# A change to a kernel

A Trainium2 kernel in Tile. Each change is traced through the code before it is run; then its result is given, and at the end why.

## The inputs

From the reference program:

~~~python
D_MODEL = 2048
BATCH = 1
SEQ = 256
DEPTH = 1
CHUNK = 64
Q_BLOCK = 128
D_PLE = 256
EPS = 1e-6
POOL_WIDTH = D_MODEL // 2
POOL_WINDOWS = (2, 4, 8, 16)
POOL_GROUPS = len(POOL_WINDOWS)
POOL_GROUP_WIDTH = POOL_WIDTH // POOL_GROUPS
V_HEAD = 128
MLA_HEADS = (D_MODEL // 2) // V_HEAD
MLA_WIDTH = MLA_HEADS * V_HEAD
QK_NOPE = 128
QK_ROPE = 64
QK_HEAD = QK_NOPE + QK_ROPE
Q_LORA = 512
KV_LORA = 512
ROPE_THETA = 10000.0
MIX_WIDTH = POOL_WIDTH + MLA_WIDTH
IN_COLS = POOL_WIDTH + Q_LORA + KV_LORA + QK_ROPE
PEER_HEADS = 8
PEER_NKEYS = 128
PEER_EXPERTS = PEER_NKEYS * PEER_NKEYS
PEER_DKEY = 256
PEER_HALF = PEER_DKEY // 2
PEER_TOPK = 16
PEER_TOK_BLOCK = 128
kernel_name = "hybrid_pool_mla_peer_ple"
_drawn_inputs = setup_inputs
def setup_inputs(seed: int = 0) -> dict:
    key = jax.random.key(seed)
    ks = jax.random.split(key, 24)
    f32 = jnp.float32
    def nrm(k, shape, scale):
        return jax.random.normal(k, shape, f32) * scale
    def gain(k, n):
        return 1.0 + 0.02 * jax.random.normal(k, (DEPTH, n), f32)
    x = jax.random.normal(ks[0], (BATCH, SEQ, D_MODEL), f32)
    p = jax.random.normal(ks[1], (DEPTH, BATCH, SEQ, D_PLE), f32)
    offs = jax.random.randint(ks[2], (BATCH, 1), 0, 4096, dtype=jnp.int32)
    positions = offs + jnp.arange(SEQ, dtype=jnp.int32)[None, :]
    return {
        "x": x,
        "p": p,
        "positions": positions,
        "mix_norm_gain": gain(ks[3], D_MODEL),
        "w_in": nrm(ks[4], (DEPTH, D_MODEL, IN_COLS), D_MODEL ** -0.5),
        "w_pool": nrm(ks[5], (DEPTH, POOL_GROUPS, POOL_GROUP_WIDTH, POOL_GROUP_WIDTH), POOL_GROUP_WIDTH ** -0.5),
        "pool_scale": 1.0 + 0.1 * jax.random.normal(ks[6], (DEPTH, POOL_WIDTH), f32),
        "q_lat_gain": gain(ks[7], Q_LORA),
        "kv_lat_gain": gain(ks[8], KV_LORA),
        "w_uq": nrm(ks[9], (DEPTH, Q_LORA, MLA_HEADS * QK_HEAD), Q_LORA ** -0.5),
        "w_ukv": nrm(ks[10], (DEPTH, KV_LORA, MLA_HEADS * (QK_NOPE + V_HEAD)), KV_LORA ** -0.5),
        "q_norm_gain": gain(ks[11], QK_HEAD),
        "k_norm_gain": gain(ks[12], QK_HEAD),
        "w_out": nrm(ks[13], (DEPTH, MIX_WIDTH, D_MODEL), MIX_WIDTH ** -0.5),
        "ffn_norm_gain": gain(ks[14], D_MODEL),
        "w_pq": nrm(ks[15], (DEPTH, D_MODEL, PEER_HEADS * PEER_DKEY), D_MODEL ** -0.5),
        "sub_k1": nrm(ks[16], (DEPTH, PEER_HEADS, PEER_NKEYS, PEER_HALF), PEER_HALF ** -0.5),
        "sub_k2": nrm(ks[17], (DEPTH, PEER_HEADS, PEER_NKEYS, PEER_HALF), PEER_HALF ** -0.5),
        "expert_u": nrm(ks[18], (DEPTH, PEER_EXPERTS, D_MODEL), D_MODEL ** -0.5),
        "expert_v": nrm(ks[19], (DEPTH, PEER_EXPERTS, D_MODEL), PEER_HEADS ** -0.5),
        "ple_norm_gain": gain(ks[20], D_MODEL),
        "w_ple_gate": nrm(ks[21], (DEPTH, D_MODEL, D_MODEL), D_MODEL ** -0.5),
        "w_ple_proj": nrm(ks[22], (DEPTH, D_PLE, D_MODEL), D_PLE ** -0.5),
    }
def setup_inputs(seed=0):
    import zlib
    import numpy as np
    out = dict(_drawn_inputs(seed))
    spreads = {}
    factors = {'mix_norm_gain': 3.13,
     'q_lat_gain': 8.0,
     'kv_lat_gain': 6.905,
     'q_norm_gain': 8.0,
     'k_norm_gain': 7.628,
     'ffn_norm_gain': 14.696,
     'ple_norm_gain': 64.0}
    for name, (base, spread) in spreads.items():
        noise = np.random.default_rng([zlib.crc32(name.encode()), seed]).standard_normal(out[name].shape)
        drawn = base * np.exp(spread * noise) if base else spread * noise
        out[name] = __import__('jax').numpy.asarray(drawn.astype(out[name].dtype))
    for name, factor in factors.items():
        out[name] = (out[name] * factor).astype(out[name].dtype)
    return out
~~~

## The kernel

This version passes the check below. Parts that the changes do not touch are left out, as marked.

~~~python
from collections import deque
import numpy as np
import concourse.bass as bass
import concourse.tile as tile
from concourse import mybir
F32 = mybir.dt.float32
F32R = mybir.dt.float32r
BF16 = mybir.dt.bfloat16
I32 = mybir.dt.int32
U32 = mybir.dt.uint32
AF = mybir.ActivationFunctionType
OP = mybir.AluOpType
AX = mybir.AxisListType
PSUM = bass.MemoryType.PSUM
DRAM = bass.MemoryType.DRAM
P = 128
T = 256
D = 2048
KT = D // P
EPS = 1e-6
NH = 8
NE = 128
TOPK = 16
NEG = -3.0e38
MASK = -1.0e30
CAPS = (33, 32, 32)
TILE0 = (0, CAPS[0], CAPS[0] + CAPS[1])
# ... lines 28 to 34 stand in the diff
    def __init__(self, nc, pool, units, loads=2, splits=2):
        self.nc, self.pool, self.units = nc, pool, units
        self.loads, self.splits = loads, splits
        self.raw = {}
        self.parts = [(u, i) for u, (_, cols, parts, _) in enumerate(units) for i in range(parts)]
        self.ready = deque()
        self.n_load = self.n_split = self.n_got = 0
        self.end = len(units)
    def load(self, upto):
        while self.n_load < min(upto + 1, self.end):
            src, cols, parts, by_part = self.units[self.n_load]
            if callable(src):
                self.raw[self.n_load] = src()
                self.n_load += 1
                continue
            raw = self.pool.tile([P, 2048], F32, name="raw", tag="raw")
            w = cols // parts
            if by_part:
                for i in range(parts):
                    self.nc.scalar.dma_start(raw[:, i * w:(i + 1) * w], src[:, i * w:(i + 1) * w])
            else:
                self.nc.sync.dma_start(raw[:, :cols], src)
            self.raw[self.n_load] = raw
            self.n_load += 1
    def split(self, upto):
        while self.n_split < min(upto + 1, len(self.parts)):
            u, i = self.parts[self.n_split]
            if u >= self.end:
                break
            self.load(u)
            _, cols, parts, _ = self.units[u]
            w = cols // parts
            r = self.raw[u][:, i * w:(i + 1) * w]
            hi = self.pool.tile([P, 1024], F32R, name="hi", tag="hi")
            lo = self.pool.tile([P, 1024], F32R, name="lo", tag="lo")
            self.nc.scalar.copy(hi[:, :w], r)
            self.nc.vector.tensor_tensor(lo[:, :w], r, hi[:, :w].bitcast(F32), op=OP.subtract)
            self.ready.append((hi[:, :w], lo[:, :w], w))
            self.n_split += 1
    def get(self):
        u, _ = self.parts[self.n_got]
        self.load(u + self.loads)
        self.split(self.n_got + self.splits)
        self.n_got += 1
        return self.ready.popleft()
def emit(tc, a):
    nc = tc.nc
    pe, act, dve, pool, sp = nc.tensor, nc.scalar, nc.vector, nc.gpsimd, nc.sync
    def f32(x):
        return x.bitcast(F32)
    def open_pool(**kw):
        cm = tc.tile_pool(bufs=1, **kw)
# ... lines 87 to 91 left out
    strm_cm = tc.tile_pool(name="stream", bufs=3)
    strm = strm_cm.__enter__()
    ps_cm = tc.tile_pool(name="ps", bufs=8, space=PSUM)
    psp = ps_cm.__enter__()
    dram_cm, dramp = open_pool(name="dram", space=DRAM)
    coefD = dramp.tile([ROWS + 1, T], F32, name="coefD")
    flag = const.tile([1, 1], I32, name="flag")
    s2_cm, s2 = open_pool(name="s2")
    def bank():
        return psp.tile([P, 512], F32, name="bank", tag="bank")
    units = []
    def unit(src, cols=2048, parts=2, by_part=False):
        units.append((src, cols, parts, by_part))
    for g in range(4):
        unit(a["w_in_q"][g], parts=4 if g == 0 else 2, by_part=g == 0)
    for c in range(2):
        for g in range(4):
            unit(a["w_in_kv"][c, g], 1152)
    for c in range(3):
        unit(a["w_uq"][c])
    for c in range(4):
        unit(a["w_ukv"][c])
    for c in range(2):
        for g in range(4):
            unit(a["w_in_p"][c, g])
    unit(a["w_pool"])
    for half in range(2):
        for n in range(4):
            for g in (2 * half, 2 * half + 1):
# ... lines 121 to 134 stand in the diff
        c = max(range(3), key=lambda c: (todo[c][1] - todo[c][0]) / total[c])
        order.append((c, todo[c][0]))
        todo[c][0] += 1
    order += [(2, CAPS[2] - 2), (2, CAPS[2] - 1)]
    for n in range(4):
        for g in range(4):
# ... lines 141 to 147 stand in the diff
            if side:
                side.popleft()()
    def flush():
        while side:
            side.popleft()()
    def mm3(ps, ah, al, bh, bl, start, stop):
        pe.matmul(ps, ah, bh, start=start, stop=False)
        pe.matmul(ps, ah, bl, start=False, stop=False)
        pe.matmul(ps, al, bh, start=False, stop=stop)
    def split_scaled(hi, lo, src, scale):
        act.activation(hi, src, AF.Copy, scale=scale)
        dve.scalar_tensor_tensor(lo, src, scale, f32(hi), op0=OP.mult, op1=OP.subtract)
    def split(hi, lo, src):
        act.copy(hi, src)
        dve.tensor_tensor(lo, src, f32(hi), op=OP.subtract)
    def evac_scaled(dst, ps, scale):
        act.activation(dst, ps, AF.Copy, scale=scale)
    def tok_mm(kts, n, lhs, psl, after=None, t_major=False):
        lh, ll = lhs
        kts = list(kts)
        i = 0
        part = 0
        while i < len(kts):
            wh, wl, w = feed.get()
# ... lines 172 to 174 left out
            order = [(j, t) for j in range(k) for t in range(2)]
            if t_major:
                order = [(j, t) for t in range(2) for j in range(k)]
            for j, t in order:
                kt = kts[i + j]
                ts = slice(t * P, (t + 1) * P)
                mm3(psl[t][:, :n], lh[:, kt, ts], ll[:, kt, ts], whv[:, j, :], wlv[:, j, :],
                    start=(i + j == 0), stop=(i + j == len(kts) - 1))
            i += k
            (after or hook)(*((part,) if after else ()))
            part += 1
    def feat_mm(bh, bl, ps, after):
        for i in range(2):
            wh, wl, _ = feed.get()
            whv = wh.rearrange("p (k n) -> p k n", n=P)
            wlv = wl.rearrange("p (k n) -> p k n", n=P)
            for j in range(8):
                kt = 8 * i + j
                mm3(ps[:, :T], whv[:, j, :], wlv[:, j, :], bh[:, kt, :], bl[:, kt, :],
                    start=(kt == 0), stop=(kt == KT - 1))
            if i == 0:
                after(0)
# ... lines 197 to 199 left out
    h = [fr.tile([P, D], F32, name=f"h{t}") for t in range(2)]
    f1_cm, f1 = open_pool(name="front1")
    gx = f1.tile([P, 64 + T], F32, name="gx", tag="qkr", bufs=2)
    sp.dma_start(gx, a["gains_x0"])
    warm = f1.tile([P, 512], F32, name="warm", tag="junk", bufs=2)[:, 0:8]
# ... lines 205 to 210 left out
    def load_x(g):
        xr = f1.tile([P, 4, T], F32, name="xr", tag="xr", bufs=2)
        if g == 0:
            sp.dma_start(xr[:, 1, :], a["xT"][:, 1, :])
            sp.dma_start(xr[:, 2:4, :], a["xT"][:, 2:4, :])
        else:
            sp.dma_start(xr, a["xT"][:, 4 * g:4 * g + 4, :])
        return xr
    def split_x(g, xr):
        for i in range(4):
            kt = 4 * g + i
            src = gx[:, 64:] if kt == 0 else xr[:, i, :]
            split_scaled(xH[:, kt, :], xL[:, kt, :], src, g_mix[:, kt:kt + 1])
    feed.load(0)
# ... lines 225 to 229 left out
    pool.affine_select(out=ident, in_=ident, compare_op=OP.not_equal, fill=1.0, base=0,
                       pattern=[[-1, P]], channel_multiplier=1)
    nhalf = const.tile([P, 8], F32, name="nhalf")
    pool.memset(nhalf, -0.5)
    def rsqrt_mean(dst, ss, n, tmp_pool):
        w = dst.shape[-1]
        v = tmp_pool.tile([P, 8], F32, name="rs_v", tag="rs_v", bufs=4)
        dve.tensor_scalar(v[:, :w], ss, 1.0 / n, EPS, op0=OP.mult, op1=OP.add)
        pool.tensor_tensor(dst, v[:, :w], nhalf[:, :w], op=OP.pow)
    zp = [f1.tile([P, 1024], F32, name=f"zp{t}", tag="zp", bufs=2) for t in range(2)]
# ... lines 240 to 243 left out
    def junk(n, dt=F32):
        return f1.tile([P, 512], F32, name="junk", tag="junk", bufs=2)[:, :n]
    def x_stats(t, q):
        act.activation(junk(512), h[t][:, 512 * q:512 * (q + 1)], AF.Square, accum_out=ssx[:, t, q:q + 1])
    psl = [bank(), bank()]
# ... lines 249 to 257 left out
    tok_mm(range(KT), 512, (xH, xL), psl, after=after_q)
    pos = f1.tile([P, 2], I32, name="pos")
    sp.dma_start(pos, a["pos"])
    invf = f1.tile([P, 32], F32, name="invf")
    sp.dma_start(invf, a["inv_freq"])
    qkg = f1.tile([P, 2, 64], F32, name="qkg")
    sp.dma_start(qkg, a["rope_gain"])
    qkn = f1.tile([P, 2], F32, name="qkn")
    sp.dma_start(qkn, a["nope_gain"])
    mrow = f1.tile([1, 2, P], BF16, name="mrow")
    pool.memset(mrow[:, 0, 0:64], 1.0)
    pool.memset(mrow[:, 0, 64:P], 0.0)
# ... lines 270 to 276 stand in the diff
    cL = s2.tile([P, 8, T], F32R, name="cL", tag="yL")
    ssl = f1.tile([P, 2, 2], F32, name="ssl")
    rl = f1.tile([P, 2, 2], F32, name="rl")
    sskr = f1.tile([P, 2], F32, name="sskr")
    zl = [f1.tile([P, 1024], F32, name=f"zl{t}", tag="xr", bufs=2) for t in range(2)]
    for t in range(2):
        act.copy(zl[t][:, 0:512], psl[t])
        sp.dma_start(h[t], a["x"][t * P:(t + 1) * P, :])
    def x_norm():
        for t in range(2):
            dve.tensor_reduce(ss1[:, t:t + 1], ssx[:, t, :], axis=AX.X, op=OP.add)
        rsqrt_mean(rstd1, ss1, D, f1)
# ... lines 289 to 291 left out
    def lat_norm(i):
        for _ in range(2):
            dve.tensor_tensor(ssl[:, :, i], ssl[:, :, i], rstd1, op=OP.mult)
        rsqrt_mean(rl[:, :, i], ssl[:, :, i], 512, f1)
        dve.tensor_tensor(rl[:, :, i], rl[:, :, i], rstd1, op=OP.mult)
    def lat_T(cb):
        pt = bank()
# ... lines 299 to 305 left out
    C2 = float(np.float32(np.round((2 * np.pi - C1) * 2 ** 21) / 2 ** 21))
    C3 = float(np.float32(2 * np.pi - C1 - C2))
    MAGIC = 12582912.0
    def tables(t):
# ... lines 310 to 312 left out
        dve.tensor_scalar(ang, invf, posf[:, t:t + 1], None, op0=OP.mult)
        n0 = f1.tile([P, 32], F32, name=f"n0{t}")
        dve.tensor_scalar(n0, ang, float(1.0 / (2 * np.pi)), MAGIC, op0=OP.mult, op1=OP.add)
        dve.tensor_scalar(n0, n0, MAGIC, None, op0=OP.subtract)
        for c in (C1, C2, C3):
            dve.scalar_tensor_tensor(ang, n0, -c, ang, op0=OP.mult, op1=OP.add)
# ... lines 319 to 321 left out
        dve.scalar_tensor_tensor(ang, ang, -1.0, ang, op0=OP.mult, op1=OP.max)
        dve.tensor_scalar(ang, ang, -1.0, float(np.pi / 2), op0=OP.mult, op1=OP.add)
        act.activation(sc[:, 0, :], ang, AF.Sin)
        sincos.append(sc)
    side.append(lambda: lat_stats(0))
    for cb in range(4):
        side.append(lambda cb=cb: lat_T(cb))
    side.append(lambda: tables(0))
    side.append(lambda: tables(1))
    for t in range(2):
        for q in (0, 2):
            side.append(lambda t=t, q=q: (x_stats(t, q), x_stats(t, q + 1)))
    side.append(x_norm)
    for c in range(2):
        psl = [bank(), bank()]
# ... lines 337 to 349 left out
        side.append(lambda cb=cb: lat_T(cb))
# ... lines 351 to 370 left out
    def rotary(dst, src, t, nh):
# ... lines 372 to 377 left out
        lo, hi = slice(0, 32), slice(32, 64)
# ... lines 379 to 409 left out
        side.extend([lambda t=t: q_stats(t, 0), lambda t=t: q_stats(t, 1), lambda t=t: q_norm(t),
                     lambda t=t: q_rot(t)])
# ... lines 412 to 417 left out
    def head_T(j, nope, which):
        dst, gcol, src, rsrc, rdst = ((qT, 0, q3s, qr, qrT), (kT, 1, kvs, kr, krT))[which]
# ... lines 420 to 432 left out
        side.extend([lambda t=t: k_stats(t, 0), lambda t=t: k_stats(t, 1), lambda t=t: k_norm(t),
                     lambda t=t: k_rot(t)])
# ... lines 435 to 445 left out
        dve.tensor_reduce(mx, s, axis=AX.X, op=OP.max)
# ... lines 447 to 483 left out
    def heads_out(j):
        po = bank()
        for i in range(2):
            hh = 2 * j + i
            pT = pTs.pop(i)
            v0, v1 = kvs[0][:, hh, 128:256], kvs[1][:, hh, 128:256]
# ... lines 490 to 506 left out
    for i in range(2):
        wh, wl, _ = feed.get()
        whv = wh.rearrange("p (g c d) -> p g c d", g=2, c=2)
        wlv = wl.rearrange("p (g c d) -> p g c d", g=2, c=2)
        for gg in range(2):
            for dt in range(2):
                pt = bank()
                for ct in range(2):
                    kb = 4 * i + 2 * gg + ct
                    ds = slice(dt * P, (dt + 1) * P)
# ... lines 517 to 520 left out
    def w_out_half(half, n, after=None):
# ... lines 522 to 539 left out
    iota = gt.tile([P, TOPK], F32, name="iota")
    pool.iota(iota, pattern=[[1, TOPK]], base=0, channel_multiplier=0,
              allow_small_or_imprecise_dtypes=True)
# ... lines 543 to 547 left out
    i2col = gt.tile([P, 1], F32, name="i2col")
    pool.iota(i2col, pattern=[[0, 1]], base=0, channel_multiplier=1, allow_small_or_imprecise_dtypes=True)
    iotab = gt.tile([P, P], BF16, name="iotab")
    pool.iota(iotab, pattern=[[1, P]], base=0, channel_multiplier=0,
              allow_small_or_imprecise_dtypes=True)
# ... lines 553 to 635 left out
    def lookup(t, half, h0):
        hs = slice(h0, h0 + 4)
        eq = sel.tile([P, 4 * TOPK, TOPK], F32, name="eq", tag="eq", bufs=1)
        sh = [P, 4 * TOPK, TOPK]
# ... lines 640 to 650 left out
        dve.tensor_reduce(sm, g, axis=AX.X, op=OP.add)
# ... lines 652 to 654 left out
    def slots_T(t):
# ... lines 656 to 658 left out
        ts = slice(t * P, (t + 1) * P)
# ... lines 660 to 689 left out
    for j in range(16):
        ps = bank()
# ... lines 692 to 698 left out
        qp = f2.tile([P, T], F32, name="qp", tag="qp", bufs=2)
# ... lines 700 to 709 left out
    st = {"tiles": 0, "groups": 0, "wk": None, "CB": None, "n_used": 0, "n_list": 0, "oh": deque(),
          "pace": 0.0, "vp": None, "asked": 0, "due": deque()}
    cms = {}
    onehots = {}
    def open_wk():
        close(sel_cm)
        cms["wk"], st["wk"] = open_pool(name="wk", side="right")
        cms["B"], pB = open_pool(name="actB", side="right")
        st["CB"] = pB.tile([P, 64, T], F32, name="CB")
    def pairs(x):
        return x.rearrange("p t (i c) -> p t i c", c=2)
    def group_hots(g):
        wk = st["wk"]
        onehots[g] = []
        sh = [P, 2, 64, 2]
        for u in range(2):
            tk = 4 * g + 2 * u
            oo = wk.tile([P, 4, 2, P], BF16, name="oo", tag="oo", bufs=3)
            m1 = wk.tile([P, 2, P], BF16, name="m1", tag="m1")
            cols = iotab.rearrange("p (i c) -> p i c", c=2)[:, None].to_broadcast(sh)
            dve.tensor_tensor(pairs(m1), cols, e1T[:, tk:tk + 2, None, :].to_broadcast(sh), op=OP.is_equal)
            dve.tensor_tensor(pairs(oo[:, 3]), cols, e2T[:, tk:tk + 2, None, :].to_broadcast(sh), op=OP.is_equal)
            for k in range(2):
                (pool if k else dve).tensor_tensor(pairs(oo[:, k]), pairs(m1),
                                                   gT[:, k, tk:tk + 2, None, :].to_broadcast(sh), op=OP.mult)
            for i in range(2):
                evac_scaled(oo[:, 2, i], m1[:, i], gT2[:, tk + i:tk + i + 1])
                onehots[g].append((oo[:, 3, i], [oo[:, k, i] for k in range(3)]))
    def group(g):
        pt = bank()
        for i, (o2, o1) in enumerate(onehots.pop(g)):
# ... lines 741 to 743 left out
        ts = slice(4 * g, 4 * g + 4)
        for C, base in ((CA, 0), (st["CB"], 64)):
            m = min(max(st["tiles"] - base, 0), 64)
            if m > 0:
                dve.tensor_tensor(C[:, 0:m, ts], pv[:, base:base + m, :], C[:, 0:m, ts], op=OP.mult)
            if m < 64:
                act.copy(C[:, m:64, ts], pv[:, base + m:base + 64, :])
        st["groups"] += 1
    def u_done(j, ps):
        C = CA if j < 64 else st["CB"]
        dst = C[:, j % 64, :]
        c = 4 * st["groups"]
        if c < T:
            act.activation(dst[:, c:], ps[:, c:T], AF.Gelu_apprx_tanh)
        if c > 0:
            tmp = st["wk"].tile([P, T], F32, name="gl", tag="gl")
# ... lines 760 to 778 stand in the diff
            apply_absolute_value=True))
        st["n_used"] = hi
    def open_vp():
        close(cms["A"])
        cms["V"], vp = open_pool(name="vp")
        st["vp"] = vp
        st["pr"] = vp.tile([P, 2 * T], F32, name="pr")
        sp.dma_start(st["pr"], a["pT"])
        vst["idx"] = [vp.tile([P, 2, NT], I32, name=f"idx{i}") for i in range(2)]
        ct = kept(512, "ct").bitcast(BF16)
        st["cb"] = ct[:, 0:3 * P].rearrange("p (c i) -> p c i", c=3)
        st["tot"] = ct[:, 3 * P:6 * P].rearrange("p (c i) -> p c i", c=3)
        st["ones"], st["tri"] = ct[:, 6 * P:7 * P], ct[:, 7 * P:8 * P]
        pool.memset(st["cb"], 0.0)
        pool.memset(st["ones"], 1.0)
# ... lines 794 to 800 stand in the diff
        m = st["used"][:, :, lo:hi]
        cf = ring([P, 2, P], F32, "cf")
        st["cf"] = [cf[:, 0, :w], m[:, 0], m[:, 1]]
        st["pos"] = cf[:, 1, :w]
        dve.tensor_scalar(m, m, 0.0, None, op0=OP.is_gt)
        dve.tensor_tensor(cf[:, 0, :w], m[:, 0], m[:, 1], op=OP.mult)
        dve.tensor_tensor(m, m, cf[:, 0:1, :w].to_broadcast([P, 2, w]), op=OP.subtract)
        dve.tensor_copy(st["cb"][:, 0, lo:hi], cf[:, 0, :w])
        dve.tensor_copy(st["cb"][:, 1:3, lo:hi], m)
    def totals(s):
        tt = bank()
        for c in range(3):
            pe.matmul(tt[:, c * P:(c + 1) * P], st["cb"][:, c], st["ones"], start=True, stop=True)
        act.copy(st["tot"].rearrange("p a b -> p (a b)"), tt[:, :3 * P])
    def ranks(s):
        lo, hi = STAGES[s:s + 2]
        st["rank"] = bank()
        for c in range(3):
            r = st["rank"][:, c * P:c * P + hi - lo]
            pe.matmul(r, st["tri"], st["cb"][:, c, lo:hi], start=True, stop=False)
            pe.matmul(r, st["tot"][:, c], st["tri"][:, lo:hi], start=False, stop=True)
    def places(s):
        lo, hi = STAGES[s:s + 2]
        w = hi - lo
        pos = st["pos"]
        okt = ring([P, 2, P], F32, "ok")
        ok, tmp = okt[:, 0, :w], okt[:, 1, :w]
        for c in range(3):
            r = st["rank"][:, c * P:c * P + w]
            cf = st["cf"][c]
            dve.scalar_tensor_tensor(ok, r, CAPS[c] * P - 0.5, cf, op0=OP.is_lt, op1=OP.mult)
            if c == 1 and s == len(STAGES) - 2:
                dve.scalar_tensor_tensor(ok, r, EARLY * P - 0.5, ok, op0=OP.is_gt, op1=OP.mult)
            dve.tensor_tensor(cf, cf, ok, op=OP.subtract)
            dve.scalar_tensor_tensor(tmp if c else pos, r, TILE0[c] * P + 1.0, ok, op0=OP.add, op1=OP.mult)
            if c:
                dve.tensor_tensor(pos, pos, tmp, op=OP.add)
        dve.tensor_scalar(pos, pos, -1.0, None, op0=OP.add)
    def places2(s):
        lo, hi = STAGES[s:s + 2]
        w = hi - lo
        lt = ring([P, 2, P], I32, "lhi")
        lhi = lt[:, :, :w]
# ... lines 844 to 896 stand in the diff
        dve.tensor_copy(vst["idx"][i], rows)
    def set_flag():
        dve.tensor_reduce(over[:, 3:4], over[:, 0:3], axis=AX.X, op=OP.max)
# ... lines 900 to 917 stand in the diff
        vst["n"] += 1
        pool.indirect_dma_start(out=raw, out_offset=None, in_=a["V"],
# ... lines 920 to 925 stand in the diff
        while st["pace"] >= 1.0:
            hook()
            st["pace"] -= 1.0
    for j in range(NE):
        ps = bank()
        if j == 0:
            def after_u0(part):
                key_scores(15)
# ... lines 934 to 936 left out
            CA = pA.tile([P, 64, T], F32, name="CA")
            for t in range(2):
                side.append(lambda t=t: decode(t))
                for half in range(2):
                    for h0 in (0, 4):
                        side.append(lambda t=t, half=half, h0=h0: lookup(t, half, h0))
                side.append(lambda t=t: gates(t))
                side.append(lambda t=t: slots_T(t))
            side.append(open_wk)
            side.append(lambda: group_hots(0))
            for g in range(64):
                side.append(lambda g=g: group(g))
                if g + 1 < 64:
                    side.append(lambda g=g: group_hots(g + 1))
        else:
            feat_mm(xnH, xnL, ps, u_hook)
        u_done(j, ps)
        if st["groups"] == 64:
            while st["asked"] < 120 and st["asked"] + 8 <= j + 1:
                for b in range(2):
                    side.append(lambda lo=st["asked"], b=b: used(lo, lo + 8, b))
                st["asked"] += 8
                if st["asked"] in STAGES:
                    st["due"].append(STAGES.index(st["asked"]) - 1)
            if j % 2 == 0 and spans[0][1] + 2 <= st["tiles"]:
                write_coefs(sp)
            if st["vp"] is None and spans[0][0] >= 64 and st["n_used"] >= 64:
# ... lines 964 to 980 stand in the diff
    pL = vp.tile([P, 2, T], F32R, name="pL")
    split(pH.rearrange("p a b -> p (a b)"), pL.rearrange("p a b -> p (a b)"), st["pr"])
    def proj(n):
        psl = [bank(), bank()]
# ... lines 985 to 1018 stand in the diff
        h2 = [pl.tile([P, D], F32, name=f"h2{t}") for t in range(2)]
# ... lines 1020 to 1048 stand in the diff
            feed.load(held + 1)
    def tail(acc, pl, h2, filler):
        sse = pl.tile([P, 2, 4], F32, name="sse")
        ss3 = pl.tile([P, 2], F32, name="ss3")
        rstd3 = pl.tile([P, 2], F32, name="rstd3")
        gH = s2.tile([P, KT, T], F32R, name="gH", tag="yH")
        gL = s2.tile([P, KT, T], F32R, name="gL", tag="yL")
        def add_values(n):
            for t in range(2):
                hs = h2[t][:, 512 * n:512 * (n + 1)]
                dve.tensor_tensor(hs, acc[t][n], hs, op=OP.add)
        def h2_stats(n):
            for t in range(2):
                jk = pl.tile([P, 512], F32, name="junk3", tag="junk3", bufs=2)
                act.activation(jk, h2[t][:, 512 * n:512 * (n + 1)], AF.Square, accum_out=sse[:, t, n:n + 1])
        def h2_T(n):
            for half in range(2):
                pt = bank()
# ... lines 1067 to 1073 left out
        def rstd():
            for t in range(2):
                dve.tensor_reduce(ss3[:, t:t + 1], sse[:, t, :], axis=AX.X, op=OP.add)
            rsqrt_mean(rstd3, ss3, D, pl)
# ... lines 1078 to 1084 left out
        for n in range(4):
            psl = [bank(), bank()]
            tok_mm(range(KT), 512, (gH, gL), psl, t_major=n == 3,
                   after=(lambda part: steps[part]()) if n == 0 else None)
            for t in range(2):
                for q in range(2 if n == 3 else 1):
                    w = 256 if n == 3 else 512
                    o = pl.tile([P, 512], F32, name="o", tag="o", bufs=4)[:, :w]
                    cs = slice(512 * n + w * q, 512 * n + w * (q + 1))
                    act.activation(o, psl[t][:, w * q:w * (q + 1)], AF.Sigmoid, scale=rstd3[:, t:t + 1])
                    dve.tensor_tensor(o, o, pp[t][:, cs], op=OP.mult)
                    dve.tensor_tensor(o, o, h2[t][:, cs], op=OP.add)
                    (sp if n == 3 and t == 1 and q == 1 else act).dma_start(a["out"][t * P:(t + 1) * P, cs], o)
    tail(acc, pl, h2, lambda: proj(3))
    close(e_cm)
    def all_values():
        fb_cm, fb = open_pool(name="fb", side="right")
        zero = fb.tile([P, 512], F32R, name="zero")
        wide = fb.tile([P, 512], F32, name="wide")
        pool.memset(wide, 0.0)
        act.copy(zero, wide)
        acc = [[bank() for _ in range(4)] for _ in range(2)]
        for t in range(2):
# ... lines 1108 to 1129 stand in the diff
        return fb_cm, fb, acc
    n_over = nc.values_load(flag, min_val=0, max_val=1 << 20)
    with tc.If(n_over > 0):
        fb_cm, fb, acc = all_values()
        h2 = load_h2(fb)
        again = []
        for n in range(4):
            for g in range(4):
                again.append((a["w_gate"][n, g], 2048, 2, False))
        feed.units, feed.parts = again, [(u, i) for u in range(16) for i in range(2)]
        feed.n_load = feed.n_split = feed.n_got = 0
        feed.raw = {}
        feed.end = len(again)
        tail(acc, fb, h2, lambda: None)
        close(fb_cm)
    close(cms["V"], cms["wk"], gt_cm, s2_cm, dram_cm, ps_cm, strm_cm, const_cm)
def _pool_matrix():
    m = np.zeros((4, T, T), np.float64)
    for g, w in enumerate(WINDOWS):
# ... lines 1149 to 1152 left out
    return np.ascontiguousarray(m.reshape(4, 2, P, T).transpose(2, 1, 0, 3), dtype=np.float32)
def _layout(inp):
# ... lines 1155 to 1159 left out
    def tok_units(w, n):
        k, m = w.shape
        return c(w.reshape(k // 512, 4, P, m // n, n).transpose(3, 0, 2, 1, 4).reshape(m // n, k // 512, P, 4 * n))
    d = {
# ... lines 1164 to 1167 left out
        "gains_x0": c(np.concatenate([
            col(i["mix_norm_gain"][0], 16), col(i["ffn_norm_gain"][0], 16), col(i["ple_norm_gain"][0], 16),
            col(i["q_lat_gain"][0], 4), col(i["kv_lat_gain"][0], 4), col(i["pool_scale"][0], 8), x.T[0:P]], axis=1)),
        "rope_gain": c(np.broadcast_to(np.stack([i["q_norm_gain"][0, 128:], i["k_norm_gain"][0, 128:]])[None],
                                       (P, 2, 64))),
        "nope_gain": c(np.stack([i["q_norm_gain"][0, :128], i["k_norm_gain"][0, :128]], axis=1)),
# ... lines 1174 to 1186 left out
        "U": c(i["expert_u"][0].reshape(NE, P, KT, P).transpose(0, 3, 2, 1).reshape(NE, P, 2048)),
# ... lines 1188 to 1192 left out
def kernel(**inputs):
# ... lines 1194 to 1198 left out
    for name, v in arrays.items():
        aps[name] = nc.dram_tensor(f"in_{name}", v.shape, mybir.dt.from_np(v.dtype), kind="ExternalInput").ap()
# ... lines 1201 to 1206 left out
~~~

## The check

Each version is built for the chip and then run in the instruction-level simulator with its race detector on. The run must end, and the outputs must be finite and agree with the reference within bounds. A version can fail by a data race, a semaphore race, a deadlock, NaN or inf, wrong values, a read of memory that it has not written, or a refusal by the build. The simulator fills memory that was never written with NaN and refuses most reads of bytes that still belong to an earlier tile. Tile gives a tile its slot at its first write; tiles of one tag take their slots in the order in which the code first writes them, while other ready work may be reordered; a deadlock over slots is found when the kernel is built.

## Change 1, to the kernel above

~~~diff
--- before.py
+++ after.py
@@ -28,7 +28,11 @@
 NT = sum(CAPS)
 ROWS = NE * P
 STAGES = (0, 96, 120, 128)
-EARLY = 6
+N0 = STAGES[1]
+EARLY = 14
+BETWEEN = 10
+START = 117
+NL = NT + NT % 2
 WINDOWS = (2, 4, 8, 16)
 ROPE_THETA = 10000.0
 class Feed:
@@ -121,14 +125,16 @@
                 unit(a["w_out"][n, g])
     for j in range(16):
         unit(a["w_pq"][j])
+    vst = {"n": 0}
+    order = [(1, i) for i in range(EARLY)]
     for j in range(NE):
         unit(a["U"][j])
+        if START <= j < START + BETWEEN:
+            unit(lambda t=order[j - START]: vst["load"](*t))
     for n in range(4):
         if n == 3:
             held = len(units)
         unit(a["w_proj"][n], 1024, 1)
-    vst = {"n": 0}
-    order = [(1, i) for i in range(EARLY)]
     todo = [[0, CAPS[0]], [EARLY, CAPS[1]], [0, CAPS[2] - 2]]
     total = [n - k for k, n in todo]
     while any(k < n for k, n in todo):
@@ -141,7 +147,7 @@
             unit(a["w_gate"][n, g])
     feed = Feed(nc, strm, units)
     feed.end = held
-    feed_v = Feed(nc, strm, [(lambda c=c, i=i: vst["load"](c, i), D, 2, False) for c, i in order], loads=3)
+    feed_v = Feed(nc, strm, [(lambda c=c, i=i: vst["load"](c, i), D, 2, False) for c, i in order[BETWEEN:]], loads=3)
     side = deque()
     def hook(n=1):
         for _ in range(n):
@@ -270,7 +276,7 @@
     pool.memset(mrow[:, 1, :], MASK)
     zrow = f1.tile([P, 512], F32, name="zrow", tag="junk", bufs=2)[0:1, :T]
     pool.memset(zrow, 0.0)
-    sp.dma_start(coefD[ROWS:ROWS + 1, :], zrow)
+    sp.dma_start(coefD[0:1, :], zrow)
     PT = f1.tile([P, 2, 4, T], F32, name="PT")
     sp.dma_start(PT, a["pool_mat"])
     cH = s2.tile([P, 8, T], F32R, name="cH", tag="yH")
@@ -760,19 +766,25 @@
             act.activation(tmp[:, :c], ps[:, :c], AF.Gelu_apprx_tanh)
             dve.tensor_tensor(dst[:, :c], tmp[:, :c], dst[:, :c], op=OP.mult)
         st["tiles"] += 1
-    coef_rows = coefD[0:ROWS, :].rearrange("(p i) t -> p i t", i=NE)
+    coef_rows = (coefD[1:1 + P * N0, :].rearrange("(p i) t -> p i t", i=N0),
+                 coefD[1 + P * N0:, :].rearrange("(p i) t -> p i t", i=NE - N0))
     spans = deque([(8 * i, 8 * i + 8) for i in range(15)] + [(120, 124), (124, 126), (126, 127), (127, 128)])
     def write_coefs(eng):
         lo, hi = spans.popleft()
         C, b = (CA, 0) if lo < 64 else (st["CB"], 64)
-        eng.dma_start(coef_rows[:, lo:hi, :], C[:, lo - b:hi - b, :])
+        rows, r = (coef_rows[0], 0) if lo < N0 else (coef_rows[1], N0)
+        eng.dma_start(rows[:, lo - r:hi - r, :], C[:, lo - b:hi - b, :])
     def kept(n, name):
         return st["wk"].tile([P, n], F32, name=name, tag="oo", bufs=3)
     def ring(shape, dt, name):
-        return st["vp"].tile(shape, dt, name=name, tag="lt", bufs=6)
+        return st["vp"].tile(shape, dt, name=name, tag="lt", bufs=3)
     def used(lo, hi, b):
         if "used" not in st:
-            st["used"] = kept(512, "used")[:, 0:2 * P].rearrange("p (b i) -> p b i", b=2)
+            ut = kept(512, "used")
+            st["used"] = ut[:, 0:2 * P].rearrange("p (b i) -> p b i", b=2)
+            st["k1"] = ut[:, 2 * P:3 * P].bitcast(BF16).rearrange("p (k c) -> p k c", c=2)
+            pool.iota(st["k1"], pattern=[[1, P], [0, 2]], base=1, channel_multiplier=0,
+                      allow_small_or_imprecise_dtypes=True)
         C, o = (CA, 0) if lo < 64 else (st["CB"], 64)
         tc.keep_in_program_order(dve.tensor_reduce(
             st["used"][:, b, lo:hi], C[:, lo - o:hi - o, b * P:(b + 1) * P], axis=AX.X, op=OP.max,
@@ -794,7 +806,9 @@
         pool.memset(st["tri"], 1.0)
         pool.affine_select(out=st["tri"], in_=st["tri"], compare_op=OP.is_gt, fill=0.0, base=0,
                            pattern=[[1, P]], channel_multiplier=-1)
-        st["lf"] = kept(512, "lf")[:, 0:2 * NT]
+        lt = kept(512, "lf")
+        st["lf"] = lt[:, 0:2 * NL].rearrange("p (a n) -> p a n", a=2)
+        st["lohi"] = lt[:, 2 * NL:2 * NL + 2 * P].bitcast(BF16).rearrange("p (a i c) -> p a i c", a=2, c=2)
     def classes(s):
         lo, hi = STAGES[s:s + 2]
         w = hi - lo
@@ -844,53 +858,55 @@
         dve.tensor_copy(lhi[:, 1], st["pos"])
         dve.tensor_single_scalar(lhi[:, 0], lhi[:, 1], P - 1, op=OP.bitwise_and)
         dve.tensor_single_scalar(lhi[:, 1], lhi[:, 1], 7, op=OP.arith_shift_right)
-        st["lohi"] = ring([P, 2, P], F32, "lohi")
-        dve.tensor_copy(st["lohi"][:, :, :w], lhi)
+        dve.tensor_copy(st["lohi"][:, :, :w], lhi[:, :, :, None].to_broadcast([P, 2, w, 2]))
         st["list"] = bank()
     def places3(s):
         cf = st["cf"]
         dve.tensor_tensor(cf[1], cf[1], cf[2], op=OP.add)
         dve.tensor_tensor(cf[1], cf[1], cf[0], op=OP.add)
         dve.tensor_reduce(over[:, s:s + 1], cf[1], axis=AX.X, op=OP.max)
-    def column(s, k):
+    def columns(s, k):
+        into_list(s)
         j = k - STAGES[s]
         lohi = st["lohi"]
-        oh = ring([P, P + 2 * NT], BF16, "oh")
-        (dve if s == 2 and j % 2 else pool).tensor_scalar(oh[:, 0:P], iotab, lohi[:, 0, j:j + 1], None,
-                                                          op0=OP.is_equal)
-        dve.tensor_scalar(oh[:, P:P + NT], iotab[:, :NT], lohi[:, 1, j:j + 1], float(k + 1),
-                          op0=OP.is_equal, op1=OP.mult)
-        dve.tensor_scalar(oh[:, P + NT:], iotab[:, :NT], lohi[:, 1, j:j + 1], i2col,
-                          op0=OP.is_equal, op1=OP.mult)
-        st["oh"].append(oh)
+        def among(a, n):
+            sh = [P, 4, n // 2, 2]
+            return (iotab[:, :n].rearrange("p (i c) -> p i c", c=2)[:, None].to_broadcast(sh),
+                    a[:, :, None, :].to_broadcast(sh))
+        ol = ring([P, 4, P], BF16, "ol")
+        oh = st["vp"].tile([P, 2, 4, NL], BF16, name="oh", tag="oh", bufs=2)
+        dve.tensor_tensor(pairs(ol), *among(lohi[:, 0, j:j + 4], P), op=OP.is_equal)
+        dve.tensor_tensor(pairs(oh[:, 0]), *among(lohi[:, 1, j:j + 4], NL), op=OP.is_equal)
+        dve.tensor_scalar(oh[:, 1], oh[:, 0], i2col, None, op0=OP.mult)
+        dve.tensor_tensor(pairs(oh[:, 0]), pairs(oh[:, 0]),
+                          st["k1"][:, k:k + 4, None, :].to_broadcast([P, 4, NL // 2, 2]), op=OP.mult)
+        for i in range(4):
+            st["oh"].append((ol[:, i], oh[:, :, i]))
     def into_list(s):
+        out = st["list"][:, :2 * NL].rearrange("p (a n) -> p a n", a=2)
         while st["oh"]:
-            oh = st["oh"].popleft()
+            ol, oh = st["oh"].popleft()
             k = st["n_list"]
-            pe.matmul(st["list"][:, :2 * NT], oh[:, 0:P], oh[:, P:], start=(k == STAGES[s]),
-                      stop=(k == STAGES[s + 1] - 1))
+            pe.matmul(out, ol, oh, start=(k == STAGES[s]), stop=(k == STAGES[s + 1] - 1))
             st["n_list"] += 1
-    def columns(s, k0, n):
-        into_list(s)
-        for k in range(k0, min(k0 + n, STAGES[s + 1])):
-            column(s, k)
     def list_end(s):
         into_list(s)
+        out = st["list"][:, :2 * NL].rearrange("p (a n) -> p a n", a=2)
         if s == 0:
-            dve.tensor_copy(st["lf"], st["list"][:, :2 * NT])
+            dve.tensor_copy(st["lf"], out)
         else:
-            dve.tensor_tensor(st["lf"], st["list"][:, :2 * NT], st["lf"], op=OP.add)
+            dve.tensor_tensor(st["lf"], out, st["lf"], op=OP.add)
     def indices(i):
-        lf = st["lf"].rearrange("p (a n) -> p a n", a=2)
-        v1, i2 = lf[:, 0], lf[:, 1]
+        v1, i2 = st["lf"][:, 0, :NT], st["lf"][:, 1, :NT]
         rows = ring([P, 2, NT], F32, "rows")
         rv, rc = rows[:, 0], rows[:, 1]
-        free = ring([P, NT], F32, "free")
+        late = ring([P, NT], F32, "late")
         dve.scalar_tensor_tensor(rv, v1, float(P), i2, op0=OP.mult, op1=OP.add)
         dve.tensor_scalar(rv, rv, -float(P), 0.0, op0=OP.add, op1=OP.max)
-        dve.scalar_tensor_tensor(rc, i2, float(NE), v1, op0=OP.mult, op1=OP.add)
-        dve.tensor_scalar(free, v1, 0.0, ROWS + 1.0, op0=OP.is_equal, op1=OP.mult)
-        dve.scalar_tensor_tensor(rc, rc, -1.0, free, op0=OP.add, op1=OP.add)
+        dve.tensor_scalar(late, i2, float(NE - 2 * N0), float((P - 1) * N0), op0=OP.mult, op1=OP.add)
+        dve.scalar_tensor_tensor(late, v1, N0 + 0.5, late, op0=OP.is_gt, op1=OP.mult)
+        dve.scalar_tensor_tensor(rc, i2, float(N0), v1, op0=OP.mult, op1=OP.add)
+        dve.tensor_tensor(rc, rc, late, op=OP.add)
         for c in (1, 2):
             seg = rc[:, TILE0[c]:TILE0[c] + CAPS[c]]
             dve.tensor_scalar(seg, seg, 2.0, c - 1.0, op0=OP.mult, op1=OP.add)
@@ -900,18 +916,18 @@
         pt = bank()
         pe.matmul(pt[0:1, 0:1], over[:, 3:4], over[:, 3:4], start=True, stop=True)
         dve.tensor_copy(flag, pt[0:1, 0:1])
-    def stage_tasks(s, n):
+    def stage_tasks(s):
         lo, hi = STAGES[s:s + 2]
         out = [lambda f=f: f(s) for f in (classes, totals, ranks, places, places2, places3)]
-        for k in range(lo, hi, n):
-            out.append(lambda k=k: columns(s, k, n))
+        for k in range(lo, hi, 4):
+            out.append(lambda k=k: columns(s, k))
         out.append(lambda: list_end(s))
         return out
     def row(c, i, which):
         n = TILE0[c] + i
         return vst["idx"][0 if c == 1 and i < EARLY else 1][:, which, n:n + 1]
     def load_v(c, i):
-        if vst["n"] < 3 or vst["n"] % 2:
+        if vst["n"] < BETWEEN + 3 or vst["n"] % 2:
             raw = st["vp"].tile([P, D], F32, name="vraw", tag="vraw", bufs=3)
         else:
             raw = strm.tile([P, D], F32, name="raw", tag="raw")
@@ -920,6 +936,48 @@
                                 in_offset=bass.IndirectOffsetOnAxis(ap=row(c, i, 0), axis=0))
         return raw
     vst["load"] = load_v
+    half_rows = coefD.rearrange("r (b t) -> (r b) t", b=2)
+    def coef_load(c, i):
+        w = T if c == 0 else P
+        cr = st["vp"].tile([P, T], F32, name="cr", tag="cr", bufs=4)
+        src = coefD if c == 0 else half_rows
+        if c == 1 and i < EARLY:
+            src = src[0:2 * (1 + P * N0), :]
+        pool.indirect_dma_start(out=cr[:, :w], out_offset=None, in_=src,
+                                in_offset=bass.IndirectOffsetOnAxis(ap=row(c, i, 1), axis=0))
+        return cr[:, :w]
+    def coef_split(cr):
+        w = cr.shape[-1]
+        ch = st["vp"].tile([P, T], F32R, name="ccH", tag="ccH", bufs=3)
+        cl = st["vp"].tile([P, T], F32R, name="ccL", tag="ccL", bufs=3)
+        split(ch[:, :w], cl[:, :w], cr)
+        return ch, cl
+    crs, ccs, acc = deque(), deque(), [None, None]
+    turns = [[j for j, (c, _) in enumerate(order) if c in (0, t + 1)] for t in range(2)]
+    def first_coefs():
+        while spans[0][0] < STAGES[1]:
+            write_coefs(sp)
+        crs.extend(coef_load(*order[n]) for n in range(3))
+    def v_tile(n, f, after=lambda i: None):
+        c = order[n][0]
+        if n + 3 < NT:
+            crs.append(coef_load(*order[n + 3]))
+        if n == 0:
+            ccs.append(coef_split(crs.popleft()))
+        if crs:
+            ccs.append(coef_split(crs.popleft()))
+        ch, cl = ccs.popleft()
+        for i in range(2):
+            vh, vl, _ = f.get()
+            for t in ((0, 1) if c == 0 else (c - 1,)):
+                if acc[t] is None:
+                    acc[t] = [bank() for _ in range(4)]
+                ts = slice(t * P, (t + 1) * P) if c == 0 else slice(0, P)
+                for q in range(2):
+                    ns = slice(512 * q, 512 * (q + 1))
+                    mm3(acc[t][2 * i + q], ch[:, ts], cl[:, ts], vh[:, ns], vl[:, ns],
+                        start=(n == turns[t][0]), stop=(n == turns[t][-1]))
+            after(i)
     CA = None
     def u_hook(*_):
         st["pace"] += 1.75 if st["wk"] and st["groups"] < 64 else 1.0
@@ -964,17 +1022,18 @@
                 open_vp()
             if st["vp"] is not None and st["due"]:
                 s = st["due"].popleft()
-                side.extend(stage_tasks(s, 3))
-                if s == 1:
-                    side.extend([lambda: indices(0), lambda: feed_v.load(2)])
+                side.extend(stage_tasks(s))
+                if s == 0:
+                    side.extend([lambda: indices(0), first_coefs])
         if j == NE - 2:
-            for b in range(2):
-                side.append(lambda b=b: used(120, 127, b))
+            side.extendleft(lambda b=b: used(120, 127, b) for b in range(2))
         u_hook()
+        if START <= j < START + BETWEEN:
+            v_tile(j - START, feed, lambda i: u_hook())
     print("left", len(side), spans)
     flush()
     while spans:
-        write_coefs(act)
+        write_coefs(sp)
     vp = st["vp"]
     pp = [vp.tile([P, D], F32, name=f"pp{t}") for t in range(2)]
     pH = vp.tile([P, 2, T], F32R, name="pH")
@@ -985,34 +1044,25 @@
         tok_mm(range(2), 512, (pH, pL), psl)
         for t in range(2):
             act.copy(pp[t][:, 512 * n:512 * (n + 1)], psl[t])
-    half_rows = coefD.rearrange("r (b t) -> (r b) t", b=2)
-    def coef_load(c, i):
-        w = T if c == 0 else P
-        cr = vp.tile([P, T], F32, name="cr", tag="cr", bufs=4)
-        pool.indirect_dma_start(out=cr[:, :w], out_offset=None, in_=coefD if c == 0 else half_rows,
-                                in_offset=bass.IndirectOffsetOnAxis(ap=row(c, i, 1), axis=0))
-        return cr[:, :w]
-    def coef_split(cr):
-        w = cr.shape[-1]
-        ch = vp.tile([P, T], F32R, name="ccH", tag="ccH", bufs=3)
-        cl = vp.tile([P, T], F32R, name="ccL", tag="ccL", bufs=3)
-        split(ch[:, :w], cl[:, :w], cr)
-        return ch, cl
     s = len(STAGES) - 2
-    crs = deque(coef_load(*order[i]) for i in range(3))
+    feed_v.load(2)
     proj(0)
-    for b in range(2):
-        used(127, 128, b)
-    classes(s)
-    totals(s)
+    with tc.high_priority():
+        for b in range(2):
+            used(127, 128, b)
+        classes(s)
+        totals(s)
     proj(1)
-    ranks(s)
-    places(s)
-    places2(s)
+    with tc.high_priority():
+        ranks(s)
+        places(s)
+        places2(s)
+    feed_v.split(0)
     proj(2)
-    ccs = deque([coef_split(crs.popleft())])
-    columns(s, 120, 4)
-    last_steps = deque([lambda: columns(s, 124, 4), lambda: list_end(s), lambda: (indices(1), places3(s)), set_flag])
+    with tc.high_priority():
+        columns(s, 120)
+    last_steps = deque([lambda: columns(s, 124), lambda: (list_end(s), indices(1)),
+                        lambda: (places3(s), set_flag())])
     close(cms["B"])
     e_cm, pl = open_pool(name="ple", side="right")
     def load_h2(pl):
@@ -1020,29 +1070,12 @@
         for t in range(2):
             sp.dma_start(h2[t], hd[t])
         return h2
-    acc = [None, None]
-    turns = [[j for j, (c, _) in enumerate(order) if c in (0, t + 1)] for t in range(2)]
-    for j, (c, _) in enumerate(order):
+    for j in range(BETWEEN, NT):
         if last_steps:
-            last_steps.popleft()()
-        if j + 3 < NT:
-            crs.append(coef_load(*order[j + 3]))
-        if crs:
-            ccs.append(coef_split(crs.popleft()))
-        ch, cl = ccs.popleft()
-        for i in range(2):
-            vh, vl, _ = feed_v.get()
-            if j == NT - 1:
-                feed.split(feed.n_got + i)
-            for t in ((0, 1) if c == 0 else (c - 1,)):
-                if acc[t] is None:
-                    acc[t] = [bank() for _ in range(4)]
-                ts = slice(t * P, (t + 1) * P) if c == 0 else slice(0, P)
-                for n in range(2):
-                    ns = slice(512 * n, 512 * (n + 1))
-                    mm3(acc[t][2 * i + n], ch[:, ts], cl[:, ts], vh[:, ns], vl[:, ns],
-                        start=(j == turns[t][0]), stop=(j == turns[t][-1]))
-        if j == 8:
+            with tc.high_priority():
+                last_steps.popleft()()
+        v_tile(j, feed_v, (lambda i: feed.split(feed.n_got + i)) if j == NT - 1 else lambda i: None)
+        if j == EARLY + 4:
             h2 = load_h2(pl)
         elif j == NT - 6:
             feed.end = len(units)
@@ -1108,22 +1141,23 @@
             for n in range(4):
                 pe.matmul(acc[t][n], zero[:, :P], zero, start=True, stop=False)
         Vt = a["V"].rearrange("(i p) d -> i p d", p=P)
-        with tc.For_i(0, NE, 1) as j:
-            raw = fb.tile([P, D], F32, name="fraw")
-            sp.dma_start(raw, Vt[bass.ds(j, 1)].rearrange("i p d -> p (i d)"))
-            cr = fb.tile([P, T], F32, name="fcr")
-            sp.dma_start(cr, coef_rows[:, bass.ds(j, 1), :].rearrange("p i t -> p (i t)"))
-            vh = fb.tile([P, D], F32R, name="fvh")
-            vl = fb.tile([P, D], F32R, name="fvl")
-            split(vh, vl, raw)
-            ch = fb.tile([P, T], F32R, name="fch")
-            cl = fb.tile([P, T], F32R, name="fcl")
-            split(ch, cl, cr)
-            for t in range(2):
-                ts = slice(t * P, (t + 1) * P)
-                for n in range(4):
-                    ns = slice(512 * n, 512 * (n + 1))
-                    mm3(acc[t][n], ch[:, ts], cl[:, ts], vh[:, ns], vl[:, ns], start=False, stop=False)
+        for rows, i0 in ((coef_rows[0], 0), (coef_rows[1], N0)):
+            with tc.For_i(0, rows.shape[1], 1) as j:
+                raw = fb.tile([P, D], F32, name="fraw")
+                sp.dma_start(raw, Vt[bass.ds(j + i0, 1)].rearrange("i p d -> p (i d)"))
+                cr = fb.tile([P, T], F32, name="fcr")
+                sp.dma_start(cr, rows[:, bass.ds(j, 1), :].rearrange("p i t -> p (i t)"))
+                vh = fb.tile([P, D], F32R, name="fvh")
+                vl = fb.tile([P, D], F32R, name="fvl")
+                split(vh, vl, raw)
+                ch = fb.tile([P, T], F32R, name="fch")
+                cl = fb.tile([P, T], F32R, name="fcl")
+                split(ch, cl, cr)
+                for t in range(2):
+                    ts = slice(t * P, (t + 1) * P)
+                    for n in range(4):
+                        ns = slice(512 * n, 512 * (n + 1))
+                        mm3(acc[t][n], ch[:, ts], cl[:, ts], vh[:, ns], vl[:, ns], start=False, stop=False)
         for t in range(2):
             for n in range(4):
                 pe.matmul(acc[t][n], zero[:, :P], zero, start=False, stop=True)
~~~

### Trace

1. The diff, hunk by hunk.
   - Constants: `N0`=96, `EARLY`=14, `BETWEEN`=10, `START`=117, `NL`=98 (NT=97).
   - Units: ten callable V units go after U[117]..U[126], and `feed_v` keeps `order[BETWEEN:]`.
   - `coefD`: the zero row moves to row 0, and the rows split into two blocks, `coef_rows[0]` and `coef_rows[1]`.
   - `ring` drops from 6 to 3 buffers. `k1` lives in the `used` tile and `lohi` in the `lf` tile.
   - `column` is replaced by a four-column `columns`, with tag `oh` (2 buffers). `indices` has a new row formula.
   - `load_v` has a new parity rule, and `coef_load`, `coef_split` and `v_tile` move before the U loop.
   - `indices(0)` now follows stage 0. Last-stage work runs under `tc.high_priority()`.
   - The fallback uses two `For_i` loops.

2. Row arithmetic. Block 0 puts expert (p,i) at 1+96p+i. Block 1 starts at 12289 and puts it at 12289+32p+(i-96).
   - `rc = i2*N0 + v1` gives 96p+i+1, which is right for i<96.
   - For i>=96, 12192-64p must be added. The code has `NE - 2*N0` = -64 and `(P-1)*N0` = 12192, gated by `v1 > 96.5`. For p=127, i=127: 12192+128+12192-8128 = 16384, the last of 16385 rows.
   - An empty slot has v1=i2=0, so rc=0, the zero row. Halves become 0 or 1, both written by `coefD[0:1, :]`.
   - `rv` clamps to 0 for an empty slot. Every product is an exact integer.

3. Does any span cross the block border? Spans are multiples of 8 up to 120, and (88,96) and (96,104) fall cleanly on either side. `rows[:, lo - r:hi - r, :]` ends at 32 for (127,128). The mapping holds.

4. Is idx[0] written before the first V gather? With `loads`=2, V0 is loaded when U[116] is fetched.
   - `asked` reaches 96 at j=95. Stage 0 then queues 6+24+1 tasks plus `indices(0)` and `first_coefs`, 33 in all, behind two `used` tasks.
   - The printed hooks are at least two per j: `after(0)` in `feat_mm` and the closing `u_hook()`. From the end of j=95 through j=115 that is 1+40=41 against 35.
   - This assumes no backlog at 95. The 64 groups end near j=62 at 1.75 pace, and `open_vp` comes near j=78, so the queue has long drained. About j=112 `first_coefs` has run. Lines 197-199 are left out.

5. Do the early gathers touch unwritten coefficient rows? `first_coefs` writes out all spans below 96, and `src[0:2 * (1 + P * N0)]` bounds the reads to block 0. `v_tile(9)` loads order[12] and `v_tile(10)` loads order[13], both (1,i) with i<14. order[14] is the first other entry: all ratios are 1, so class 0 is chosen. Its coefficient load is in `v_tile(11)` and its V load is in `feed_v.load(4)` at the same n. At j=11 the popped step is `(list_end(s), indices(1))`, printed before `v_tile`. The order is sound by one step.

6. Early list completeness. `places` filters ranks below EARLY*P only for the last stage, while idx[0] is now fixed after stage 0. Could stage 1 fill a slot below 1792? Ranks grow by column, so it happens only if fewer than 1792 class-1 experts lie in columns 0-95. Each token half makes 128*8*16=16384 picks over 16384 experts. Near-uniform use gives about 3800 experts of one half only, near the cap of 4096, and three quarters of that is about 2800. Even a total of 2400 would pass. No line guards stage 1, so this rests on the data, with a wide margin.

7. `columns` by hand, k=0, 60 and 92. `ol` is [P,4,128] and `oh` is [P,2,4,98]. `pairs(oh[:, 0])` is [P,4,49,2], matching `among(...,98)` and `k1[:, k:k+4, None, :]`. In stage 2, k=120 and 124 give j=0 and 4 within w=8. `oh[:, 1]` is made from the equality before `oh[:, 0]` is multiplied. Values reach 128 in k+1, 127 in p and -1 in `lohi`, all exact in bf16. The matmul output is [128,2,98], 196 fp32 in one bank. `n_list` gives start at 0, 96 and 120 and stop at 95, 119 and 127.

8. Kept bytes. `used` takes 256 floats and `k1` takes 128 more. `lf` takes 196 and `lohi` 256, ending at 452 of 512. Three tiles share the three `oo` slots: used, ct, lf. `k1` is written by its iota before any column reads it. `lohi[:, :, :w]` covers every column read in its stage.

9. Do three `lt` slots deadlock? In stage 2 `cf` lives until `places3`, now the last step. With `ok`, then `lhi`, at most three are live. Both `ol` tiles are consumed by `list_end`, and then `rows`+`late`+`cf` make exactly three. `oh(k)` is consumed by `into_list` before `oh(k+4)` is written. It fits.

10. Space in vp, bytes: pr 2048, idx about 1600, lt 3072, oh 3136, vraw 24576, cr 4096, ccH+ccL 6144, pp 16384, pH+pL 4096. That is 65152, and CA, whose place is freed, was 65536. Growth over the passing form is 64 bytes.

11. PSUM. `acc[0]` holds four banks from j=117. Beside it, U's `ps`, `rank` (or `tt`) and `list` give at most 7 in code order. After the loop: four, two for `proj`, list and rank make 8, and `act.copy` frees the proj pair. `acc[1]` starts at n=14, after `set_flag` at n=12. The accumulation flags follow `turns`, with start at 0 and 14.

12. Stream slots. `feed_v.split(0)` takes one hi/lo while only proj 2's part is held, and by `v_tile(10)` that is free. vraw serves n=0..13, then odd n. V13's gather waits for V10's second split, which runs on other engines and needs nothing from the gather. Parity at the tail is unchanged, so `feed.load(held + 1)` meets the same raw slots. `feed.split` at the last tile now comes after the matmuls, needing no more slots.

13. Remaining. `extendleft` puts used(120,127) ahead of any tasks still queued, and stage 1's accesses to `used` touch only columns 96..119. CB is closed after the last write and reduce. The fallback loops cover 96 and 32 columns with V offset `i0`, inside one accumulation group. The gather index is read per partition through `row`. DRAM order between the sp writes and pool gathers is a tracked dependency. The Trainium skill's DMA page says a shared queue would not order them, and here the completion waits are generated.

14. Weighing. No certain fault was found. The riskiest new access is the V0 gather during U[116], reading idx[0]; it is closed by `side.extend([lambda: indices(0), first_coefs])` with 41 hooks against 35 tasks. The unfiltered stage 1 in `places` is next, a small wrong-values risk, then slot pressure under the new priorities. The forecast is a pass.

Verdict before the run: it passes the check (chance of passing: 80 in 100).

### Result

The version passed the check.

## Why change 1 passed

A near version read memory that it had not written, or went out of bounds:

~~~text
RuntimeError: Attempt to read data for sbuf tensor idx1_11063 (id: 1318) accessed memory that's potentially conflicting with
  - CA_3820 (line 995, 
~~~

From that version to this one:

~~~diff
--- before.py
+++ after.py
@@ -1062,5 +1062,5 @@
     with tc.high_priority():
         columns(s, 120)
-    last_steps = deque([lambda: columns(s, 124), lambda: list_end(s), lambda: indices(1),
+    last_steps = deque([lambda: columns(s, 124), lambda: (list_end(s), indices(1)),
                         lambda: (places3(s), set_flag())])
     close(cms["B"])
~~~

The tightest place is the first use of the second index table. `row` picks it when `c == 1 and i < EARLY` fails. With `EARLY = 14`, that first happens at `order[14]`, which is (0, 0) because all three ratios start at 1. Both its gathers are issued in `v_tile(11)`: `crs.append(coef_load(*order[n + 3]))`, and the V load through `feed_v.get()` with `loads=3`. The loop starts at `BETWEEN` = 10 and pops one step before each tile. So n=10 takes `columns(s, 124)` and n=11 takes `(list_end(s), indices(1))`, which writes the table just before its first read.

The near version made `list_end` and `indices(1)` separate steps, so `indices(1)` ran at n=12. At n=11 the gathers were traced with nothing yet written to `idx1`. A tile gets its slot at its first write, so the bytes still belonged to an earlier tile. The message names exactly that: a read of `idx1_11063` conflicting with `CA`. The likely reader is the coefficient gather, issued first; the message does not name the instruction. The deciding rule, write before first read in program order, comes from the code and the message.

On a chip. No chip run of this version is shown, and a pass in the simulator leaves that open.

The trace in hindsight. The forecast was right. Step 5 decided it: `order[14]` first reads the second table at n=11, and the popped step writes it first, "sound by one step". The near version's failure confirms that margin. 

Step 14 ranks the first table's V0 gather as riskiest, though step 5's one-step margin was the tighter one. Step 4's 41 hooks against 35 tasks rests on a drained queue. Step 6 rests on an estimate of the data: no printed line guards stage 1, and the pass covers only the tested inputs; others are not run. The pass settles the doubts about slots, space and banks in the build and simulator.

To carry over. When deferred steps are popped one per loop trip and the loop prefetches several items ahead, find the first prefetch that needs each table and check that the step writing it is popped no later than that trip and before the prefetch.
